# A change to a kernel

A Trainium2 kernel in raw Bass. Each change is traced through the code before it is run; then its result is given, and at the end why.

## The inputs

From the reference program:

~~~python
D_MODEL = 1024
BATCH = 1
SEQ = 256
DEPTH = 2
N_MIXERS = 2
MIX_WIDTH = D_MODEL
MEM_TOKENS = 256
MEM_HEADS = 4
MEM_WIDTH = MIX_WIDTH // 4
MEM_HEAD_DIM = MEM_WIDTH // MEM_HEADS
MAIN_WIDTH = MIX_WIDTH - MEM_WIDTH
ML_HEADS = 4
ML_HEAD_DIM = MAIN_WIDTH // ML_HEADS
ML_CHUNK = 64
CONV_WIDTH = 4
MLA_HEADS = 6
MLA_NOPE = 128
MLA_ROPE = 64
MLA_QK = MLA_NOPE + MLA_ROPE
MLA_V = MAIN_WIDTH // MLA_HEADS
Q_LORA = 384
KV_LORA = 128
ROPE_THETA = 10000.0
Q_BLOCK = 128
D_FF = 3584
N_EXPERTS = 8
TOP_K = 2
EPS = 1e-6
ML_IN = 4 * MAIN_WIDTH + 2 * ML_HEADS + MEM_WIDTH
MLA_IN = Q_LORA + KV_LORA + MLA_ROPE + MEM_WIDTH
kernel_name = "hybrid_mlstm_mla_memory_moe"
_drawn_inputs = setup_inputs
def setup_inputs(seed: int = 0) -> dict:
    key = jax.random.key(seed)
    ks = iter(jax.random.split(key, 48))
    f32 = jnp.float32
    nrm = lambda shape, fan_in: jax.random.normal(next(ks), shape, f32) * fan_in ** -0.5
    gain = lambda n: 1.0 + 0.02 * jax.random.normal(next(ks), (n,), f32)
    x = jax.random.normal(next(ks), (BATCH, SEQ, D_MODEL), f32)
    mem = jax.random.normal(next(ks), (BATCH, MEM_TOKENS, D_MODEL), f32)
    offset = jax.random.randint(next(ks), (BATCH, 1), 0, 1024, dtype=jnp.int32)
    positions = offset + jnp.arange(SEQ, dtype=jnp.int32)[None, :]
    return {
        "x": x, "mem": mem, "positions": positions,
        "mem_norm": gain(D_MODEL), "w_mem_kv": nrm((D_MODEL, 2 * MEM_WIDTH), D_MODEL),
        "ln_mix0": gain(D_MODEL), "w_in0": nrm((D_MODEL, ML_IN), D_MODEL),
        "conv_w0": nrm((CONV_WIDTH, 2 * MAIN_WIDTH), CONV_WIDTH),
        "b_i0": 0.1 * jax.random.normal(next(ks), (ML_HEADS,), f32),
        "b_f0": 3.0 + 0.1 * jax.random.normal(next(ks), (ML_HEADS,), f32),
        "h_norm0": gain(ML_HEAD_DIM), "mq_norm0": gain(MEM_HEAD_DIM), "mk_norm0": gain(MEM_HEAD_DIM),
        "w_out0": nrm((MIX_WIDTH, D_MODEL), MIX_WIDTH),
        "ln_ffn0": gain(D_MODEL), "w_gate0": nrm((D_MODEL, D_FF), D_MODEL),
        "w_up0": nrm((D_MODEL, D_FF), D_MODEL), "w_down0": nrm((D_FF, D_MODEL), D_FF),
        "ln_mix1": gain(D_MODEL), "w_in1": nrm((D_MODEL, MLA_IN), D_MODEL),
        "cq_norm1": gain(Q_LORA), "ckv_norm1": gain(KV_LORA),
        "w_uq1": nrm((Q_LORA, MLA_HEADS * MLA_QK), Q_LORA),
        "w_ukv1": nrm((KV_LORA, MLA_HEADS * (MLA_NOPE + MLA_V)), KV_LORA),
        "q_norm1": gain(MLA_QK), "k_norm1": gain(MLA_QK),
        "mq_norm1": gain(MEM_HEAD_DIM), "mk_norm1": gain(MEM_HEAD_DIM),
        "w_out1": nrm((MIX_WIDTH, D_MODEL), MIX_WIDTH),
        "ln_ffn1": gain(D_MODEL), "w_router1": nrm((D_MODEL, N_EXPERTS), D_MODEL),
        "we_gate1": nrm((N_EXPERTS, D_MODEL, D_FF), D_MODEL),
        "we_up1": nrm((N_EXPERTS, D_MODEL, D_FF), D_MODEL),
        "we_down1": nrm((N_EXPERTS, D_FF, D_MODEL), D_FF),
    }
def setup_inputs(seed=0):
    import zlib
    import numpy as np
    out = dict(_drawn_inputs(seed))
    spreads = {}
    factors = {'mem_norm': 3.296,
     'b_i0': 64.0,
     'mq_norm0': 8.0,
     'mk_norm0': 4.388,
     'ln_mix1': 3.004,
     'cq_norm1': 4.691,
     'ckv_norm1': 3.122,
     'q_norm1': 2.763,
     'k_norm1': 4.873,
     'mq_norm1': 8.0,
     'mk_norm1': 8.0,
     'ln_ffn1': 4.959}
    for name, (base, spread) in spreads.items():
        noise = np.random.default_rng([zlib.crc32(name.encode()), seed]).standard_normal(out[name].shape)
        drawn = base * np.exp(spread * noise) if base else spread * noise
        out[name] = __import__('jax').numpy.asarray(drawn.astype(out[name].dtype))
    for name, factor in factors.items():
        out[name] = (out[name] * factor).astype(out[name].dtype)
    return out
~~~

## The kernel

This version passes the check below. Parts that the changes do not touch are left out, as marked.

~~~python
from contextlib import ExitStack
import concourse.bass as bass
from concourse import mybir
F32 = mybir.dt.float32
F32R = mybir.dt.float32r
I32 = mybir.dt.int32
ALU = mybir.AluOpType
ACT = mybir.ActivationFunctionType
AX = mybir.AxisListType.X
P = 128
EPS = 1e-6
ROPE_THETA = 10000.0
# ... lines 13 to 32 left out
):
    _, S, D = x.shape
    TB = S // P
    KD = D // P
    MH = 4
    MEMW = w_mem_kv.shape[1] // 2
    MD = MEMW // MH
# ... lines 40 to 45 left out
    NOPE = 128
    ROPE = MD
    HALF = ROPE // 2
    QKD = q_norm1.shape[0]
    AH = w_uq1.shape[1] // QKD
    VD = MAIN // AH
    QL = w_uq1.shape[0]
# ... lines 53 to 60 left out
    with ExitStack() as ctx:
        sem_of = {}
        def sem(name):
            if name not in sem_of:
                sem_of[name] = ctx.enter_context(nc.semaphore(name))
            return sem_of[name]
        def sb(name, shape, dt=F32, scope=ctx):
            return scope.enter_context(nc.sbuf_tensor(name, shape, dt))
        B = [ctx.enter_context(nc.psum_tensor(f"bank{i}", [P, 512], F32)) for i in range(8)]
# ... lines 70 to 75 left out
        xr = sb("xr", [P, TB, D])
# ... lines 77 to 79 left out
        before = sb("before", [P, P])
        negmask = sb("negmask", [P, 3, P])
        iota = sb("iota", [P, P])
# ... lines 83 to 92 left out
        q_cs = sb("q_cs", [P, TB, 2, 2, HALF])
        kmT = sb("kmT", [P, 2, S])
        vm = sb("vm", [P, TB, MEMW])
        small = sb("small", [P, 64])
        msmall = sb("msmall", [P, 4, TB * MH])
# ... lines 98 to 103 left out
        G = {name: a for name, (a, _) in rows.items()}
# ... lines 105 to 109 left out
        stat = sb("stat", [P, 5, 40])
# ... lines 111 to 127 left out
        with part:
            c1 = sb("c1", [P, TB, QL + P], scope=part)
            c2 = sb("c2", [P, TB, ROPE + MEMW], scope=part)
            qS = sb("qS", [P, TB, AH, QKD], scope=part)
            kS = sb("kS", [P, TB, AH, NOPE], scope=part)
            vS = sb("vS", [P, TB, AH, VD], scope=part)
            rotq = sb("rotq", [P, TB, AH, ROPE], scope=part)
            rotk = sb("rotk", [P, TB, AH, ROPE], scope=part)
            kr = sb("kr", [P, 4, TB, ROPE], scope=part)
            scr = sb("scr", [P, AH, 384], scope=part)
            qT = sb("qT", [P, AH, S], scope=part)
            kT = sb("kT", [P, AH, S], scope=part)
            qrT = sb("qrT", [P, AH // 2, S], scope=part)
            krT = sb("krT", [P, AH // 2, S], scope=part)
# ... lines 142 to 173 left out
        flat3 = lambda t: t.rearrange("p a b -> p (a b)")
        pT = flat(qS[:, :, :, :]).rearrange("p (h c) -> p h c", h=AH)
        mem_rows = (flat3(decay[:, :, :])[:, 0:D], late[:, :])
        kmTs_0, kmTs_1 = km[:, :, :], c1[:, 0, :].rearrange("p (a s) -> p a s", a=2)
        pm = lambda t, hd: flat3(xr[:, :, :])[:, (t * MH + hd) * S:(t * MH + hd + 1) * S]
        by_block = lambda ap: ap.rearrange("p (t s) -> p t s", t=TB)
        pmT_0 = lambda hd: by_block(flat3(og[:, :, :])[:, hd * 512:(hd + 1) * 512] if hd < 3 else late[:, 0:512])
        pmT_1 = lambda hd: xr[:, :, hd * S:(hd + 1) * S]
# ... lines 182 to 210 left out
        C_OUT1 = C_IN1 + len(chunks)
# ... lines 212 to 238 left out
        N_EARLY = 2 * KD
        N_ROW_DMAS = len(rows) - len(EARLY) + 2 + 4 + 1
        TILE_OUT0, TILE_IN1, TILE_OUT1 = 5, 7, 15
# ... lines 242 to 252 stand in the diff
        tile_bank = lambda t, tb: B[4 + 2 * (t % 2) + tb]
        def copied(t):
            return t + 1 if t <= TILE_OUT0 else t
# ... lines 256 to 259 left out
        def _(sp):
# ... lines 261 to 270 left out
            def small_rows():
                n_dma = 0
                sp.wait_ge(sem("pool_step"), 1)
# ... lines 274 to 279 left out
                for g, vec in ((G_QN, q_norm1), (G_KN, k_norm1)):
                    sp.dma_start(gain_rows[g:g + 1, :], vec.rearrange("(o n) -> o n", o=1)[:, 0:NOPE]).then_inc(
                        sem("rows_here"), 16)
                    n_dma += 1
                for g, vec in ((G_MQ[0], mq_norm0), (G_MQ[1], mq_norm1), (G_MK[0], mk_norm0), (G_MK[1], mk_norm1)):
                    sp.dma_start(gain_rows[g:g + 1, :].rearrange("o (r d) -> o r d", r=2),
                                 vec.rearrange("(o r d) -> o r d", o=1, r=1).to_broadcast([1, 2, MD])).then_inc(
# ... lines 287 to 300 left out
                def step(c, f, last=None, more=more):
                    for w in (gate, up):
                        for j in range(2):
                            fetch(c, UP, w(j, f), more)
                            c += 1
                    if last is not None:
                        for j in range(2):
                            fetch(c, DOWN, down(j, last), more)
                            c += 1
# ... lines 310 to 314 left out
            for c, src in straight.items():
                if c < C_FFN:
                    if c != C_MEM:
                        fetch(c, sizes[c], src)
                    if c == RAW_SLOTS - 1:
                        small_rows()
                        sp.dma_start(qrope_bc[:, :], q_norm1[NOPE:QKD].partition_broadcast(P)).then_inc(
                            sem("tables_here"), 16)
                        sp.dma_start(krope_bc[:, :], k_norm1[NOPE:QKD].partition_broadcast(P)).then_inc(
# ... lines 324 to 365 left out
        def _(pool):
            n = 0
            def step(ins):
                nonlocal n
                n += 1
                ins.then_inc(sem("pool_step"), 1)
            def fill(t, value, pattern, base, cm, op, other):
                step(pool.memset(t, value))
                pool.wait_ge(sem("pool_step"), n)
# ... lines 375 to 379 left out
            pool.wait_ge(sem("pool_step"), n)
# ... lines 381 to 387 left out
            pool.wait_ge(sem("pool_step"), n)
# ... lines 389 to 399 left out
            pool.wait_ge(sem("pool_step"), n)
            pool.memset(small[:, 0:2], 0.0).then_inc(sem("consts_ready"), 1)
            def turn_halves(src, dst, t1, t2, c, s):
# ... lines 403 to 405 left out
                pool.wait_ge(sem("pool_step"), n)
                step(pool.tensor_tensor(dst[:, :, 0:HALF], t1, t2, ALU.subtract))
                pool.wait_ge(sem("pool_step"), n)
                step(pool.tensor_tensor(t1, b, c, ALU.mult))
                step(pool.tensor_tensor(t2, a, s, ALU.mult))
                pool.wait_ge(sem("pool_step"), n)
                return pool.tensor_tensor(dst[:, :, HALF:ROPE], t1, t2, ALU.add)
            pool.wait_ge(sem("tables_here"), 16 * 4)
            pool.wait_ge(sem("rope_ready"), 2)
            pool.wait_ge(sem("tile_evacuated"), copied(TILE_IN1 + 1))
            pool.tensor_tensor(kr[:, 0], k_r, k_r, ALU.mult).then_inc(sem("kr_squared"), 1)
            step(pool.tensor_tensor(kr[:, 1], k_r, krope_bc[:, :].unsqueeze(1).to_broadcast([P, TB, ROPE]), ALU.mult))
# ... lines 418 to 435 stand in the diff
            pool.dma_start(tokens(h_rows), h[:, :, :]).then_inc(sem("h_rows_here"), 16)
            pool.memset(y_out[:, :], 0.0).then_inc(sem("y_cleared"), 1)
            pool.wait_ge(sem("y_cleared"), 1)
# ... lines 439 to 459 left out
        def _(pe):
            def mm(o, a, b, start, stop, **kw):
                return pe.matmul(o, a, b, start=start, stop=stop, skip_group_check=True, **kw)
# ... lines 463 to 517 left out
            def proj(parts, n, ready=None, between=None, rows_first=False, turn_order=(1, 2, 3, 4), inside=None, late=None, behind_first=None):
                t = tiles[0]
                tiles[0] += 1
                if t >= 2:
                    pe.wait_ge(sem("tile_evacuated"), copied(t - 2))
                columns(parts, n, [tile_bank(t, tb) for tb in range(TB)], ready, between, rows_first, turn_order,
                        inside, late, behind_first=behind_first)
            def ukv(i):
                t, c = tiles[0], C_UKV + i
                tiles[0] += 1
                if i < 2:
                    pe.wait_ge(sem("tile_evacuated"), copied(t - 2))
                for half in range(2):
                    pe.wait_ge(lo_ready, 2 * c + half + 1)
                    w = [split_piece(x, c, (2, 256), half) for x in wS]
                    for tb in range(TB):
                        for a, b in TERMS:
                            last = mm(three_banks(t, tb)[:, half * 256:(half + 1) * 256],
                                      xT[a][:, 3, tb * P:(tb + 1) * P], w[b][:, 0, :], (a, b) == (0, 0), (a, b) == TERMS[-1])
                    last.then_inc(piece_used, 1)
# ... lines 538 to 544 stand in the diff
            pe.wait_ge(sem("ident_ready"), 1)
            keep_busy(12, 6)
            for t in range(TB):
                pe.wait_ge(sem(f"mem_here{t}"), 16)
# ... lines 549 to 570 left out
            def gates_turned():
                pe.wait_ge(sem("tile_evacuated"), 1)
# ... lines 573 to 600 left out
            for t in range(4):
# ... lines 602 to 605 left out
                for j in range(2):
# ... lines 607 to 620 left out
                            gates_turned()
                    if (t, j) == (0, 0):
                        rest_turned()
                    if (t, j) == (1, 0):
# ... lines 625 to 634 stand in the diff
                                  kmTs[r, hd // 2, :], True, True)
                    last.then_inc(sem("mem_scores"), 1)
            def mem_turned(layer):
                for hd in range(MH):
                    pe.wait_ge(sem("mem_probs"), MH * layer + hd + 1)
                    for t in range(TB):
                        for mb in range(2):
# ... lines 642 to 653 stand in the diff
            def head_blocks(hd):
                b = QB * (hd // 2)
                if hd % 2 == 0:
                    return (slice(0, P), b), (slice(0, LD - P), b + 1)
                return (slice(LD - P, P), b + 1), (slice(0, P), b + 2)
# ... lines 659 to 668 left out
            def head_sums():
                pe.wait_ge(sem("tile_evacuated"), 3)
                for hd in range(LH):
                    pe.wait_ge(sem("mweights_ready"), hd + 1)
                    bank = B[hd]
                    mm(bank[:, 0:LD + 1], decay[:, hd, 0:P], vA[:, 0, hd, 0:LD + 1], True, True)
                    mm(bank[:, S:S + LD + 1], decay[:, hd, P:S], vA[:, 0, hd, 0:LD + 1], True, False)
                    mm(bank[:, S:S + LD + 1], decay[:, hd, S:S + P], vA[:, 1, hd, 0:LD + 1], False, True).then_inc(
                        sem("mnum_psum"), 1)
            pe.wait_ge(sem("decay_exp"), LH)
# ... lines 679 to 685 stand in the diff
            def block_turned(t):
                pe.wait_ge(sem("rows_added"), t + 1)
                for k in range(KD):
# ... lines 689 to 777 left out
            def c1_turned():
                pe.wait_ge(sem("tile_evacuated"), copied(TILE_IN1))
# ... lines 780 to 784 left out
            pe.wait_ge(sem("tile_evacuated"), copied(TILE_IN1 + 1))
# ... lines 786 to 793 left out
            def heads_turned(src, b, dst):
                for hd in (2 * b, 2 * b + 1):
                    for t in range(TB):
                        last = pe.transpose(dst[:, (hd % 2) * S + t * P:(hd % 2) * S + (t + 1) * P],
                                            src[:, t, hd, 0:NOPE], ident[:, :])
                last.then_inc(sem("headsT_psum"), 1)
            def pair_turned(src, j, dst):
                for t in range(TB):
# ... lines 802 to 820 stand in the diff
                for t in range(TB):
                    dst = bank[:, 0:P] if t == 0 else bank[:, P:P + S]
                    q, k = slice(t * P, (t + 1) * P), slice(0, (t + 1) * P)
                    mm(dst, qT[:, hd, q], kT[:, hd, k], True, False)
                    last = mm(dst, qrT[r, hd // 2, q], krT[r, hd // 2, k], False, True)
                last.then_inc(sem("scores_psum"), 1)
            def probs_turned(hd):
                pe.wait_ge(sem("probs_ready"), hd + 1)
                for i in range(3):
                    last = pe.transpose(B[4 + hd % 4][:, i * P:(i + 1) * P], scr[:, hd, i * P:(i + 1) * P], ident[:, :])
                last.then_inc(sem("pT_psum"), 1)
            def values(hd):
                pe.wait_ge(sem("pT_ready"), hd + 1)
                bank, c = B[(2, 3, 0)[hd // 2]], (hd % 2) * S
                mm(bank[:, c:c + P], vS[:, 0, hd, :], pT[:, hd, 0:P], True, True)
                mm(bank[:, c + P:c + S], vS[:, 0, hd, :], pT[:, hd, P:S], True, False)
                last = mm(bank[:, c + P:c + S], vS[:, 1, hd, :], pT[:, hd, S:S + P], False, True)
                if hd % 2:
                    last.then_inc(sem("xT_psum"), 1)
            def mem_rows_turned():
                for kk in range(2):
                    for t in range(TB):
# ... lines 843 to 873 stand in the diff
            probs_turned(4)
            values(3)
            values(4)
            probs_turned(5)
            proj(full(C_OUT1, 512), 512, ready=22, turn_order=(2, 3, 4, 1), behind_first=lambda: values(5))
            proj(full(C_OUT1 + 2, 512), 512, rows_first=True)
# ... lines 880 to 899 left out
            mm(B[5][:, 2 * NE:3 * NE], ones[:, :], mask[:, 1, :], False, True).then_inc(sem("slots_psum"), 1)
# ... lines 901 to 913 left out
            def turn_next(u):
                pe.wait_ge(sem("onehot_ready"), u + 2)
                pe.wait_ge(sem("turned"), u + 1)
# ... lines 917 to 1046 left out
        def _(act):
            steps = [0]
            def step(ins):
                steps[0] += 1
                ins.then_inc(sem("act_step"), 1)
            def settle():
                act.wait_ge(sem("act_step"), steps[0])
# ... lines 1054 to 1063 left out
            def splits_to(p):
                while done[0] <= p:
                    split_high(done[0], shape_of(done[0] // 2))
                    done[0] += 1
# ... lines 1068 to 1081 left out
            def high_T(nk, base, gain, bank0=0, after=None, k0=0):
                for b in range(nk // 2):
# ... lines 1084 to 1086 left out
                    for kk in range(2):
                        k = 2 * b + kk
                        ins = act.activation(xT_hi[:, k0 + k, :], B[bank0 + b][:, kk * S:(kk + 1) * S], ACT.Copy,
                                             scale=1.0 if gain is None else gains[:, gain + k:gain + k + 1])
# ... lines 1091 to 1093 left out
            act.wait_ge(sem("pool_step"), 1)
# ... lines 1095 to 1127 left out
            ins.then_inc(sem("tile_evacuated"), 1)
            def qk_out(t):
# ... lines 1130 to 1136 left out
                for q in range(QB):
                    b = QB * t + q
                    w = (TAPS - 1) * QKB + b
                    ins = act.activation(qkT[:, b, :], B[2 * (t % 2) + q // 2][:, (q % 2) * S:(q % 2 + 1) * S], ACT.Copy,
                                         scale=convw[:, w:w + 1])
# ... lines 1142 to 1168 left out
            def mem_exps(layer):
                act.wait_ge(sem("mem_bias"), layer + 1)
                for hd in range(MH):
                    for t in range(TB):
                        c = t * MH + hd
                        ins = act.activation(pm(t, hd), B[hd][:, t * S:(t + 1) * S], ACT.Exp,
                                             bias=msmall[:, 1, c:c + 1], scale=msmall[:, 0, c:c + 1],
                                             accum_out=msmall[:, 2, c:c + 1])
                    ins.then_inc(sem("mem_probs"), 1)
            def mem_turned(layer, pmT):
                for hd in range(MH):
                    act.wait_ge(sem("mem_pT_psum"), MH * layer + hd + 1)
                    act.activation(pmT(hd), by_block(B[hd][:, :]), ACT.Copy).then_inc(sem("mem_pT"), 1)
# ... lines 1182 to 1186 left out
                ins.then_inc(sem("tile_evacuated"), 1)
# ... lines 1188 to 1196 left out
                    ins.then_inc(sem("tile_evacuated" if tb else "gate_first"), 1)
# ... lines 1198 to 1225 left out
            def half_sumsq(t, half):
                r = slice(half * 512, (half + 1) * 512)
                sumsq(h[:, t, r], 2 * t + half, xr[:, t, r]).then_inc(sem("sumsq_ready"), 1)
            act.wait_ge(sem("tile_evacuated"), copied(TILE_OUT0))
            for t in range(TB):
                half_sumsq(t, 0)
            for t in range(TB):
                act.wait_ge(sem("rows_added"), t + 1)
                half_sumsq(t, 1)
                for b in range(2):
                    act.wait_ge(sem("xT_psum"), 12 + 2 * t + b + 1)
                    for kk in range(4):
                        k = 4 * b + kk
                        ins = act.activation(xT_hi[:, k, t * P:(t + 1) * P], B[2 * t + b][:, kk * P:(kk + 1) * P], ACT.Copy,
                                             scale=gains[:, G["ffn0"] + k:G["ffn0"] + k + 1])
                    ins.then_inc(sem("xT_hi_ready"), 1)
            rows_added[0] = TB
            def silu_gate(c, more, n):
# ... lines 1244 to 1246 left out
                for tb in range(TB):
                    ins = act.activation(silu_g[:, tb * FC:(tb + 1) * FC], B[tb][:, :], ACT.Silu,
                                         scale=stat[:, 4, 36 + tb:37 + tb])
# ... lines 1250 to 1287 left out
            for tb in range(TB):
                ins = act.activation(c1[:, tb, :], tile_bank(TILE_IN1, tb)[:, :], ACT.Copy,
                                     scale=stat[:, 4, 36 + tb:37 + tb])
            ins.then_inc(sem("tile_evacuated"), 1)
            act.wait_ge(sem("tile_evacuated"), copied(TILE_IN1))
            for n, cols in enumerate((slice(0, QL), slice(QL, QL + P))):
                for tb in range(TB):
                    act.activation(scr[:, 2 * n + tb, 0:cols.stop - cols.start], c1[:, tb, cols],
                                   ACT.Square, accum_out=stat[:, 0, L0 + 2 * n + tb:L0 + 1 + 2 * n + tb]).then_inc(
# ... lines 1297 to 1301 left out
            for tb in range(TB):
                ins = act.activation(c2[:, tb, :], tile_bank(TILE_IN1 + 1, tb)[:, 0:320], ACT.Copy,
                                     scale=stat[:, 4, 36 + tb:37 + tb])
            ins.then_inc(sem("tile_evacuated"), 1)
# ... lines 1306 to 1308 left out
            def ukv_out(i):
                whole(C_UKV + i + 1)
                for part_i, dst in ((0, kS), (1, vS)):
# ... lines 1312 to 1315 left out
                    ins.then_inc(sem("keys_copied" if part_i == 0 else "tile_evacuated"), 1)
            def uq_out(i):
                whole(C_UQ + i + 1)
                for tb in range(TB):
                    ins = act.activation(qS[:, tb, 2 * i:2 * i + 2, :].rearrange("p h d -> p (h d)"),
                                         three_banks(TILE_UQ + i, tb)[:, 0:384], ACT.Copy,
                                         scale=stat[:, 4, L0 + tb:L0 + 1 + tb])
# ... lines 1323 to 1331 stand in the diff
            two = lambda ap: ap.rearrange("p h s -> p (h s)")
            ukv_out(0)
            act.wait_ge(sem("tile_evacuated"), copied(TILE_IN1 + 1))
            act.activation(mq_squares.rearrange("p (t n) -> p t n", t=TB), c2[:, :, ROPE:], ACT.Square).then_inc(
# ... lines 1336 to 1339 left out
            act.activation(qmT[:, :, :].rearrange("p a s -> p (a s)"), B[2][:, :], ACT.Copy).then_inc(sem("qmT_copied"), 1)
            splits_to(2 * C_UQ + 5)
            ukv_out(2)
# ... lines 1343 to 1364 stand in the diff
            def probs_exp(hd):
                act.wait_ge(sem("score_bias"), hd + 1)
                for t in range(TB):
                    c = t * AH + hd
                    part_s = scr[:, hd, 0:P] if t == 0 else scr[:, hd, P:P + S]
# ... lines 1370 to 1381 stand in the diff
            probs_turned(2)
            high_T(2, 22, None, bank0=3, k0=6)
            splits_to(2 * C_OUT1 + 2)
            probs_exp(4)
            probs_turned(3)
# ... lines 1387 to 1395 left out
            act.wait_ge(sem("tile_evacuated"), copied(TILE_OUT1))
            for t in range(TB):
                sumsq(h[:, t, 0:512], 2 * t, xr[:, t, 0:512]).then_inc(sem("sumsq_ready"), 1)
# ... lines 1399 to 1401 left out
            for t in range(TB):
                act.wait_ge(sem("rows_added"), 2 * TB + t + 1)
                sumsq(h[:, t, 512:1024], 2 * t + 1, xr[:, t, 512:1024]).then_inc(sem("sumsq_ready"), 1)
            act.wait_ge(sem("sumsq_ready"), 8 * TB)
            for t in range(TB):
                act.activation(xr[:, t, :], h[:, t, :], ACT.Copy).then_inc(sem("rows_kept"), 1)
            def gathered(u):
                for b in range(2):
                    act.wait_ge(sem("gather_psum"), 2 * u + b + 1)
                    for kk in range(4):
                        k = 4 * b + kk
                        ins = act.activation(xT_hi[:, k, 0:P], B[b][:, kk * P:(kk + 1) * P], ACT.Copy,
                                             scale=gains[:, G["ffn1"] + k:G["ffn1"] + k + 1])
                    ins.then_inc(sem("gather_hi"), 1)
            def e_silu(c, more, n):
# ... lines 1417 to 1419 left out
                act.activation(silu_g[:, 0:FC], B[0][:, :], ACT.Silu, scale=gslot[:, 1:2]).then_inc(sem("esilu_done"), 1)
# ... lines 1421 to 1424 left out
            def keep_gate(u):
                act.wait_ge(sem("slots_known"), u + 1)
                act.activation(gslot[:, :], slot[:, 0:2], ACT.Copy).then_inc(sem("turned"), 1)
            def unit(u, last=False):
# ... lines 1429 to 1432 left out
                act.wait_ge(sem("turned"), u + 1)
# ... lines 1434 to 1466 left out
                for half in range(2):
                    if last and half:
                        act.wait_ge(piece_used, 2 * (C_MOE + FFN_CHUNKS + more))
                    act.activation((ys_hi if last else y_out)[:, half * 512:(half + 1) * 512], B[4 + half][:, :], ACT.Copy,
                                   scale=gslot[:, 0:1]).then_inc(sem("ys_hi" if last else "y_scaled"), 1)
# ... lines 1472 to 1475 left out
            act.activation(rt[:, 8, :, 0:1], rt[:, 7, :, 0:1], ACT.Exp).then_inc(sem("top_exp"), 1)
# ... lines 1477 to 1493 left out
        def _(dve):
            steps = [0]
            def step(ins):
                steps[0] += 1
                ins.then_inc(sem("dve_step"), 1)
            def settle():
                dve.wait_ge(sem("dve_step"), steps[0])
            def chain(ins):
                step(ins)
                settle()
# ... lines 1504 to 1509 left out
            def splits_to(p):
                while done[0] <= p:
                    split_low(done[0], shape_of(done[0] // 2))
                    done[0] += 1
            def variance(n, width, c0=0):
                chain(dve.tensor_scalar(stat[:, 1, c0:c0 + n], stat[:, 0, c0:c0 + n], ROOT_SCALE / width, ROOT_SCALE * EPS,
                                        ALU.mult, ALU.add))
            def rsqrt(n, c0=0):
                v, t, r = stat[:, 1, c0:c0 + n], stat[:, 2, c0:c0 + n], stat[:, 4, c0:c0 + n]
                chain(dve.tensor_scalar(r.bitcast(I32), v.bitcast(I32), -0.5, RSQRT_BITS, ALU.mult, ALU.add))
                chain(dve.tensor_tensor(t, r, r, ALU.mult))
                chain(dve.tensor_tensor(t, t, v, ALU.mult))
                chain(dve.scalar_tensor_tensor(out=t, in0=t, scalar=-10.0 / 3.0, in1=t, op0=ALU.add, op1=ALU.mult))
                chain(dve.scalar_tensor_tensor(out=r, in0=t, scalar=5.0, in1=r, op0=ALU.add, op1=ALU.mult))
                chain(dve.tensor_tensor(t, r, r, ALU.mult))
                chain(dve.scalar_tensor_tensor(out=t, in0=t, scalar=9.0 / 64.0, in1=v, op0=ALU.mult, op1=ALU.mult))
                chain(dve.scalar_tensor_tensor(out=r, in0=t, scalar=-3.0, in1=r, op0=ALU.add, op1=ALU.mult))
# ... lines 1527 to 1581 left out
            dve.wait_ge(sem("tile_evacuated"), 1)
# ... lines 1583 to 1635 left out
            dve.tensor_scalar(kmTs_0, kmT[:, :, :], small[:, 40:41], float(MD) ** -0.5, ALU.mult, ALU.mult).then_inc(
# ... lines 1637 to 1642 left out
            def mem_max(layer):
                for hd in range(MH):
                    dve.wait_ge(sem("mem_scores"), MH * layer + hd + 1)
                    step(dve.tensor_reduce(msmall[:, 3, hd:hd + MH + 1:MH],
                                           B[hd][:, :].rearrange("p (t s) -> p t s", t=TB), AX, ALU.max))
                settle()
                dve.scalar_tensor_tensor(out=msmall[:, 1, :], in0=msmall[:, 3, :], scalar=-1.0, in1=msmall[:, 0, :],
                                         op0=ALU.mult, op1=ALU.mult).then_inc(sem("mem_bias"), 1)
            def mem_out(layer):
                dve.wait_ge(sem("mem_probs"), MH * (layer + 1))
                chain(dve.reciprocal(msmall[:, 3, :], msmall[:, 2, :]))
# ... lines 1654 to 1660 stand in the diff
            splits_to(2 * C_V + 9)
            splits_to(2 * C_V + 11)
            mem_out(0)
# ... lines 1664 to 1695 left out
            def gated(half, t):
                if t:
                    dve.wait_ge(sem("tile_evacuated"), 4 + half)
# ... lines 1699 to 1732 left out
            def rope_tables():
# ... lines 1734 to 1738 left out
                dve.tensor_tensor(q_cs[:, :, 1, 1, :], cos[:, :, :], g1, ALU.mult).then_inc(sem("q_tables"), 1)
            first_rows = [1]
            def add_tile(t, c, half):
# ... lines 1742 to 1751 left out
                if not half:
                    ins.then_inc(sem("tile_evacuated"), 1)
# ... lines 1754 to 1784 left out
            dve.tensor_copy(small[:, 62:63], stat[:, 4, 36:37]).then_inc(sem("ffn_scale"), 1)
# ... lines 1786 to 1819 left out
            for tb in range(TB):
                dve.wait_ge(sem("aT_hi_last"), tb + 1)
                dve.tensor_tensor(xT_lo[:, 0:FB, tb * P:(tb + 1) * P], B[tb][:, :].rearrange("p (q s) -> p q s", q=FB),
                                  F(xT_hi[:, 0:FB, tb * P:(tb + 1) * P]), ALU.subtract).then_inc(sem("aT_last"), 1)
# ... lines 1824 to 1842 left out
            dve.tensor_copy(small[:, 62:63], stat[:, 4, 36:37]).then_inc(sem("mix1_scale"), 1)
# ... lines 1844 to 1848 left out
            dve.tensor_copy(small[:, 62:63], stat[:, 4, L0:L0 + 1]).then_inc(sem("lora_scale"), 1)
# ... lines 1850 to 1854 left out
            dve.tensor_scalar(kmTs_1, kmT[:, :, :], small[:, 61:62], float(MD) ** -0.5, ALU.mult, ALU.mult).then_inc(
                sem("mem_ops_ready"), 1)
            splits_to(2 * C_UQ + 1)
            def key_sums(i):
                dve.wait_ge(sem("keys_copied"), i + 1)
                heads = slice(2 * i, 2 * i + 2)
                sq = k_squares[:, i * 512:(i + 1) * 512].rearrange("p (t h d) -> p t h d", t=TB, h=2)
                chain(dve.tensor_tensor(sq, kS[:, :, heads, :], kS[:, :, heads, :], ALU.mult))
# ... lines 1863 to 1871 stand in the diff
                              ALU.add).then_inc(sem("mq_summed"), 1)
            splits_to(2 * C_UQ + 3)
            key_sums(1)
            dve.wait_ge(sem("kr_squared"), 1)
            step(dve.tensor_reduce(stat[:, 0, 38:40], kr[:, 0], AX, ALU.add))
            splits_to(2 * C_UQ + 5)
            key_sums(2)
# ... lines 1879 to 1886 stand in the diff
            rkv = rk.rearrange("p (t h) -> p t h", t=TB)
            dve.wait_ge(sem("kr_turned"), 1)
            for t in range(TB):
# ... lines 1890 to 1905 stand in the diff
                                       B[(hd + 4) % 8][:, 0:384].rearrange("p (b c) -> p b c", b=3), negmask[:, :, :], ALU.add))
                top = stat[:, 3, 3 * hd:3 * hd + 3]
                chain(dve.tensor_reduce(top, scr[:, hd, :].rearrange("p (b c) -> p b c", b=3), AX, ALU.max))
                chain(dve.tensor_tensor(top[:, 1:2], top[:, 1:2], top[:, 2:3], ALU.max))
                dve.scalar_tensor_tensor(out=small[:, 12 + hd:12 + hd + AH + 1:AH], in0=top[:, 0:2], scalar=-1.0,
                                         in1=small[:, hd:hd + AH + 1:AH], op0=ALU.mult, op1=ALU.mult).then_inc(
                    sem("score_bias"), 1)
            def probs_scaled(hd):
                dve.wait_ge(sem("probs_exp"), hd + 1)
                rs = slice(36 + hd, 36 + hd + AH + 1, AH)
                chain(dve.reciprocal(small[:, rs], small[:, 24 + hd:24 + hd + AH + 1:AH]))
# ... lines 1917 to 1934 stand in the diff
            probs_scaled(4)
            softmax(5)
            low_T(2, 23, None, bank0=2)
            probs_scaled(5)
            low_T(2, 24, None, bank0=3, k0=2)
            splits_to(2 * C_OUT1 + 3)
# ... lines 1941 to 1981 left out
            scale = stat[:, 4, 36:36 + TB]
# ... lines 1983 to 1986 left out
            dve.tensor_tensor(rt[:, 7, :, 0], rt[:, 7, :, 1], scale, ALU.mult).then_inc(sem("top_diff"), 1)
# ... lines 1988 to 2003 left out
            def current(u):
                dve.tensor_copy(cur[:, 0:3, :].unsqueeze(1), tab[:, bass.ds(u, 1), :, :]).then_inc(sem("cur_ready"), 1)
# ... lines 2006 to 2051 left out
                dve.wait_ge(sem("turned"), u + 1)
# ... lines 2053 to 2163 left out
~~~

## The check

Each version is built for the chip and then run in the instruction-level simulator with its race detector on. The run must end, and the outputs must be finite and agree with the reference within bounds. A version can fail by a data race, a semaphore race, a deadlock, NaN or inf, wrong values, a read of memory that it has not written, or a refusal by the build. The simulator fills memory that was never written with NaN and refuses most reads of bytes that still belong to an earlier tile.

## Change 1, to the kernel above

~~~diff
--- before.py
+++ after.py
@@ -242,11 +242,12 @@
         TILE_UKV, TILE_UQ = TILE_IN1 + 2, TILE_IN1 + 5
         H12 = TB * AH
         Q0, MQ0, K0, L0 = 0, H12, H12 + TB * MH, 2 * H12 + TB * MH
-        three_banks = lambda t, tb: B[(6, 4, 0)[(t - TILE_UKV) % 3] + tb]
+        three_banks = lambda t, tb: B[(6, 4, 0, 6, 4, 6)[t - TILE_UKV] + tb]
         q2 = [scr[:, 0:4, :].rearrange("p a b -> p (a b)")[:, i * H12 * ROPE:(i + 1) * H12 * ROPE].rearrange(
             "p (t h a d) -> p t h a d", t=TB, h=AH, a=2) for i in range(2)]
-        q_squares = [flat3(xr[:, :, :])[:, 0:768], flat3(xr[:, :, :])[:, 768:1536],
-                     scr[:, 4:6, :].rearrange("p a b -> p (a b)")]
+        last_pair = scr[:, 4:6, :].rearrange("p a b -> p (a b)")
+        q_squares = [None, (last_pair[:, 0:384], last_pair[:, 384:768]),
+                     (c1[:, 1, 0:384], flat3(c2[:, :, :])[:, 0:384])]
         k_squares = kT[:, :, :].rearrange("p h s -> p (h s)")
         mq_squares = qT[:, :, :].rearrange("p h s -> p (h s)")[:, 0:TB * MEMW]
         k_r = c2[:, :, 0:ROPE]
@@ -418,18 +419,6 @@
             pool.wait_ge(sem("pool_step"), n)
             turn_halves(kr[:, 1], kr[:, 2], kr[:, 3, :, 0:HALF], kr[:, 3, :, HALF:], cos[:, :, :],
                         sin[:, :, :]).then_inc(sem("kr_turned"), 1)
-            pool.wait_ge(sem("q_tables"), 1)
-            for t in range(3):
-                heads = slice(2 * t, 2 * t + 2)
-                pool.wait_ge(sem("tile_evacuated"), copied(TILE_UQ + t))
-                for i in range(2):
-                    for tb in range(TB):
-                        step(pool.tensor_tensor(q2[i][:, tb, heads], qS[:, tb, heads, NOPE:].rearrange(
-                            "p h (a d) -> p h a d", a=2), q_cs[:, tb, i].unsqueeze(1).to_broadcast([P, 2, 2, HALF]), ALU.mult))
-                pool.wait_ge(sem("pool_step"), n)
-                step(pool.tensor_tensor(rotq[:, :, heads, 0:HALF], q2[0][:, :, heads, 0], q2[0][:, :, heads, 1], ALU.subtract))
-                pool.tensor_tensor(rotq[:, :, heads, HALF:ROPE], q2[1][:, :, heads, 0], q2[1][:, :, heads, 1],
-                                   ALU.add).then_inc(sem("q_turned"), 1)
             tokens = lambda rows: rows[0:S, :].rearrange("(b p) d -> p b d", p=P)
             pool.wait_ge(sem("rows_added"), 3 * TB)
             pool.dma_start(tokens(x_rows), h[:, :, :]).then_inc(sem("x_rows_here"), 16)
@@ -538,7 +527,7 @@
             def uq(i):
                 t = tiles[0]
                 tiles[0] += 1
-                pe.wait_ge(sem("tile_evacuated"), copied(t - 3))
+                pe.wait_ge(sem("tile_evacuated"), copied(t - (2 if i == 2 else 3)))
                 columns([(C_UQ + i, (3, 384), range(3))], 384, [three_banks(t, tb) for tb in range(TB)])
             def full(c, n):
                 return [(c, (KD // 2, n), range(0, 4)), (c + 1, (KD // 2, n), range(4, 8))]
@@ -625,10 +614,10 @@
                         keys_turned()
                     if (t, j) == (1, 1):
                         peaks()
-            def mem_scores(layer, kmTs):
+            def mem_scores(layer, kmTs, heads=range(MH)):
                 pe.wait_ge(sem("qk_copied"), 4)
                 pe.wait_ge(sem("mem_ops_ready"), layer + 1)
-                for hd in range(MH):
+                for hd in heads:
                     r = slice(MD * (hd % 2), MD * (hd % 2) + MD)
                     for t in range(TB):
                         last = mm(B[hd][:, t * S:(t + 1) * S], qmT[r, hd // 2, t * P:(t + 1) * P],
@@ -642,12 +631,12 @@
                             last = pe.transpose(B[hd][:, (t * 2 + mb) * P:(t * 2 + mb + 1) * P],
                                                 pm(t, hd)[:, mb * P:(mb + 1) * P], ident[:, :])
                     last.then_inc(sem("mem_pT_psum"), 1)
-            def mem_sums(layer, pmT):
+            def mem_sums(layer, pmT, bank):
                 for hd in range(MH):
                     pe.wait_ge(sem("mem_pT"), MH * layer + hd + 1)
                     for t in range(TB):
                         for mb in range(2):
-                            last = mm(B[0][:, (t * MH + hd) * MD:(t * MH + hd + 1) * MD],
+                            last = mm(bank[:, (t * MH + hd) * MD:(t * MH + hd + 1) * MD],
                                       pmT(hd)[:, t, mb * P:(mb + 1) * P],
                                       vm[:, mb, hd * MD:(hd + 1) * MD], mb == 0, mb == 1)
                 last.then_inc(sem("mem_out_psum"), 1)
@@ -679,7 +668,7 @@
             proj(full(C_V, 384), 384, between=lambda: mem_scores(0, kmTs_0))
             pe.wait_ge(sem("kmT_ready"), 1)
             proj(full(C_V + 2, 384), 384, between=lambda: mem_turned(0))
-            mem_sums(0, pmT_0)
+            mem_sums(0, pmT_0, B[0])
             proj(full(C_V + 4, 384), 384, between=head_scores, late=head_sums)
             proj(full(C_V + 6, 384), 384, rows_first=True)
             transpose_rows(lambda t, k: y[:, t, k * P:(k + 1) * P], KD, after=("y_ready", 0))
@@ -802,19 +791,22 @@
                     last = pe.transpose(dst[:, t * P:(t + 1) * P],
                                         src[:, t, 2 * j:2 * j + 2, :].rearrange("p h d -> p (h d)"), ident[:, :])
                 return last
-            pe.wait_ge(sem("tile_evacuated"), copied(TILE_UQ))
+            pe.wait_ge(sem("qmT_copied"), 1)
+            pe.wait_ge(sem("tile_evacuated"), copied(TILE_UQ + 1))
             heads_turned(qS, 0, B[3])
-            pe.wait_ge(sem("qmT_copied"), 1)
+            heads_turned(qS, 1, B[2])
+            mem_scores(1, kmTs_1, (0, 1))
             pe.wait_ge(sem("k_ready"), 1)
-            heads_turned(kS, 0, B[2])
-            pe.wait_ge(sem("tile_evacuated"), copied(TILE_UQ + 1))
-            pair_turned(rotk, 0, B[5][:, 0:S])
-            pair_turned(rotk, 1, B[5][:, S:2 * S]).then_inc(sem("headsT_psum"), 1)
-            pe.wait_ge(sem("q_turned"), 2)
-            pair_turned(rotq, 0, B[4][:, 0:S])
-            pair_turned(rotq, 1, B[4][:, S:2 * S]).then_inc(sem("headsT_psum"), 1)
-            heads_turned(qS, 1, B[7])
-            heads_turned(kS, 1, B[6])
+            heads_turned(kS, 0, B[4])
+            heads_turned(kS, 1, B[5])
+            pe.wait_ge(sem("tile_evacuated"), copied(TILE_UQ + 2))
+            pair_turned(rotk, 0, B[6][:, 0:S])
+            pair_turned(rotk, 1, B[6][:, S:2 * S]).then_inc(sem("headsT_psum"), 1)
+            pe.wait_ge(sem("headsT_ready"), 2)
+            mem_scores(1, kmTs_1, (2, 3))
+            pe.wait_ge(sem("q_turned"), 1)
+            pair_turned(rotq, 0, B[7][:, 0:S])
+            pair_turned(rotq, 1, B[7][:, S:2 * S]).then_inc(sem("headsT_psum"), 1)
             def scores(hd):
                 bank = B[(hd + 4) % 8]
                 r = slice(ROPE * (hd % 2), ROPE * (hd % 2) + ROPE)
@@ -843,31 +835,30 @@
                         last = pe.transpose(B[3][:, kk * S + t * P:kk * S + (t + 1) * P],
                                             y[:, t, MAIN + kk * P:MAIN + (kk + 1) * P], ident[:, :])
                 last.then_inc(sem("xT_psum"), 1)
-            pe.wait_ge(sem("headsT_ready"), 4)
+            pe.wait_ge(sem("headsT_ready"), 6)
             scores(0)
             scores(1)
+            scores(2)
+            mem_turned(1)
+            scores(3)
+            for hd in range(MH):
+                pe.wait_ge(sem("mem_pT"), MH + hd + 1)
             heads_turned(kS, 2, B[2])
-            pe.wait_ge(sem("tile_evacuated"), copied(TILE_UQ + 2))
             heads_turned(qS, 2, B[3])
-            pe.wait_ge(sem("q_turned"), 3)
+            pe.wait_ge(sem("q_turned"), 2)
             pair_turned(rotk, 2, B[0][:, 0:S])
             pair_turned(rotq, 2, B[0][:, S:2 * S]).then_inc(sem("headsT_psum"), 1)
-            pe.wait_ge(sem("headsT_ready"), 6)
-            scores(2)
+            mem_sums(1, pmT_1, B[1])
+            probs_turned(0)
             pe.wait_ge(sem("headsT_ready"), 10)
-            mem_scores(1, kmTs_1)
-            scores(3)
-            probs_turned(0)
-            mem_turned(1)
+            scores(4)
+            values(0)
             probs_turned(1)
-            mem_sums(1, pmT_1)
-            values(0)
             values(1)
             pe.wait_ge(sem("mem_added"), 2)
-            scores(4)
+            scores(5)
             mem_rows_turned()
             probs_turned(2)
-            scores(5)
             probs_turned(3)
             pe.wait_ge(sem("xT_ready"), 23)
             values(2)
@@ -1323,9 +1314,15 @@
                 ins.then_inc(sem("tile_evacuated"), 1)
             def q_squared(i):
                 act.wait_ge(sem("tile_evacuated"), copied(TILE_UQ + i))
-                act.activation(q_squares[i].rearrange("p (t n) -> p t n", t=TB),
-                               qS[:, :, 2 * i:2 * i + 2, :].rearrange("p t h d -> p t (h d)"), ACT.Square).then_inc(
-                    sem("q_squared"), 1)
+                for tb in range(TB):
+                    if i == 0:
+                        for hd in (0, 1):
+                            ins = act.activation(last_pair[:, (2 * tb + hd) * QKD:(2 * tb + hd + 1) * QKD], qS[:, tb, hd, :],
+                                                 ACT.Square, accum_out=stat[:, 0, Q0 + tb * AH + hd:Q0 + tb * AH + hd + 1])
+                    else:
+                        ins = act.activation(q_squares[i][tb], qS[:, tb, 2 * i:2 * i + 2, :].rearrange("p h d -> p (h d)"),
+                                             ACT.Square)
+                ins.then_inc(sem("q_squared"), 1)
             def turned(dst, src, n, **kw):
                 act.wait_ge(sem("headsT_psum"), n)
                 act.activation(dst, src, ACT.Copy, **kw).then_inc(sem("headsT_ready"), 1)
@@ -1343,22 +1340,22 @@
             uq_out(0)
             q_squared(0)
             uq_out(1)
-            q_squared(1)
-            act.activation(small[:, 63:64], iota[:, 0:1], ACT.Exp)
             uq_out(2)
             act.wait_ge(sem("mq_summed"), 1)
             turned(two(qT[:, 0:2, :]), B[3][:, :], 1, scale=small[:, 60:61])
-            turned(two(kT[:, 0:2, :]), B[2][:, :], 2)
-            turned(two(krT[:, 0:2, :]), B[5][:, :], 3)
-            turned(two(qrT[:, 0:2, :]), B[4][:, :], 4)
+            turned(two(qT[:, 2:4, :]), B[2][:, :], 2, scale=small[:, 60:61])
+            turned(two(kT[:, 0:2, :]), B[4][:, :], 3)
+            turned(two(kT[:, 2:4, :]), B[5][:, :], 4)
+            turned(two(krT[:, 0:2, :]), B[6][:, :], 5)
+            q_squared(1)
+            turned(two(qrT[:, 0:2, :]), B[7][:, :], 6)
+            act.activation(small[:, 63:64], iota[:, 0:1], ACT.Exp)
             q_squared(2)
-            turned(two(qT[:, 2:4, :]), B[7][:, :], 5, scale=small[:, 60:61])
-            turned(two(kT[:, 2:4, :]), B[6][:, :], 6)
-            splits_to(2 * C_OUT1)
-            turned(two(kT[:, 4:6, :]), B[2][:, :], 7)
-            turned(two(qT[:, 4:6, :]), B[3][:, :], 8, scale=small[:, 60:61])
-            turned(krT[:, 2, :], B[0][:, 0:S], 9)
-            turned(qrT[:, 2, :], B[0][:, S:2 * S], 9)
+            def last_pair_turned():
+                turned(two(kT[:, 4:6, :]), B[2][:, :], 7)
+                turned(two(qT[:, 4:6, :]), B[3][:, :], 8, scale=small[:, 60:61])
+                turned(krT[:, 2, :], B[0][:, 0:S], 9)
+                turned(qrT[:, 2, :], B[0][:, S:2 * S], 9)
             def probs_turned(hd):
                 act.wait_ge(sem("pT_psum"), hd + 1)
                 act.activation(pT[:, hd, :], B[4 + hd % 4][:, 0:384], ACT.Copy).then_inc(sem("pT_ready"), 1)
@@ -1370,12 +1367,14 @@
                     ins = act.activation(part_s, part_s, ACT.Exp, bias=small[:, 12 + c:13 + c], scale=small[:, c:c + 1],
                                          accum_out=small[:, 24 + c:25 + c])
                 ins.then_inc(sem("probs_exp"), 1)
+            mem_exps(1)
+            mem_turned(1, pmT_1)
             probs_exp(0)
+            last_pair_turned()
             probs_exp(1)
-            mem_exps(1)
             probs_turned(0)
-            mem_turned(1, pmT_1)
             probs_exp(2)
+            splits_to(2 * C_OUT1)
             probs_turned(1)
             splits_to(2 * C_OUT1 + 1)
             probs_exp(3)
@@ -1654,7 +1653,7 @@
                 dve.wait_ge(sem("mem_out_psum"), layer + 1)
                 dve.tensor_tensor(
                     y[:, :, MAIN:].rearrange("p t (h d) -> p t h d", h=MH),
-                    B[0][:, :].rearrange("p (t h d) -> p t h d", t=TB, h=MH),
+                    B[layer][:, :].rearrange("p (t h d) -> p t h d", t=TB, h=MH),
                     msmall[:, 3, :].rearrange("p (t h) -> p t h", t=TB).unsqueeze(3).to_broadcast([P, TB, MH, MD]),
                     ALU.mult).then_inc(sem("mem_added"), 1)
             mem_max(0)
@@ -1863,9 +1862,21 @@
                 step(dve.tensor_reduce(stat[:, 0, K0:K0 + H12].rearrange("p (t h) -> p t h", t=TB)[:, :, heads], sq, AX, ALU.add))
             def query_sums(i):
                 dve.wait_ge(sem("q_squared"), i + 1)
-                step(dve.tensor_reduce(
-                    stat[:, 0, Q0:Q0 + H12].rearrange("p (t h) -> p t h", t=TB)[:, :, 2 * i:2 * i + 2],
-                    q_squares[i].rearrange("p (t h d) -> p t h d", t=TB, h=2), AX, ALU.add))
+                if i > 0:
+                    for tb in range(TB):
+                        c = Q0 + tb * AH + 2 * i
+                        step(dve.tensor_reduce(stat[:, 0, c:c + 2], q_squares[i][tb].rearrange("p (h d) -> p h d", h=2), AX,
+                                               ALU.add))
+            def queries_rotated(heads):
+                n = heads.stop - heads.start
+                for i in range(2):
+                    for tb in range(TB):
+                        step(dve.tensor_tensor(q2[i][:, tb, heads], qS[:, tb, heads, NOPE:].rearrange(
+                            "p h (a d) -> p h a d", a=2), q_cs[:, tb, i].unsqueeze(1).to_broadcast([P, n, 2, HALF]), ALU.mult))
+                settle()
+                step(dve.tensor_tensor(rotq[:, :, heads, 0:HALF], q2[0][:, :, heads, 0], q2[0][:, :, heads, 1], ALU.subtract))
+                dve.tensor_tensor(rotq[:, :, heads, HALF:ROPE], q2[1][:, :, heads, 0], q2[1][:, :, heads, 1],
+                                  ALU.add).then_inc(sem("q_turned"), 1)
             key_sums(0)
             dve.wait_ge(sem("mq_squared"), 1)
             dve.tensor_reduce(stat[:, 0, MQ0:MQ0 + TB * MH], mq_squares.rearrange("p (n d) -> p n d", n=TB * MH), AX,
@@ -1879,8 +1890,10 @@
             settle()
             kss = stat[:, 0, K0:K0 + H12].rearrange("p (t h) -> p t h", t=TB)
             chain(dve.tensor_tensor(kss, kss, stat[:, 0, 38:40].unsqueeze(2).to_broadcast([P, TB, AH]), ALU.add))
+            dve.wait_ge(sem("mq_summed"), 1)
+            variance(TB * MH, MD, MQ0)
             variance(H12, QKD, K0)
-            rsqrt(H12, K0)
+            rsqrt(TB * MH + H12, MQ0)
             rk = stat[:, 4, K0:K0 + H12]
             kv = kS[:, :, :, :].rearrange("p t h d -> p (t h) d")
             step(dve.tensor_tensor(kv, kv, rk.unsqueeze(2).to_broadcast([P, H12, NOPE]), ALU.mult))
@@ -1890,16 +1903,17 @@
                 ins = dve.tensor_tensor(rotk[:, t], kr[:, 2, t, :].unsqueeze(1).to_broadcast([P, AH, ROPE]),
                                         rkv[:, t].unsqueeze(2).to_broadcast([P, AH, ROPE]), ALU.mult)
             ins.then_inc(sem("k_ready"), 1)
+            dve.wait_ge(sem("q_tables"), 1)
+            dve.wait_ge(sem("tile_evacuated"), copied(TILE_UQ + 1))
+            queries_rotated(slice(0, 4))
+            chain(dve.tensor_copy(msmall[:, 0, :], stat[:, 4, MQ0:MQ0 + TB * MH]))
+            mem_max(1)
             for i in range(3):
                 query_sums(i)
             settle()
-            dve.wait_ge(sem("mq_summed"), 1)
             variance(H12, QKD, Q0)
-            variance(TB * MH, MD, MQ0)
-            rsqrt(H12 + TB * MH, Q0)
-            step(dve.tensor_copy(msmall[:, 0, :], stat[:, 4, MQ0:MQ0 + TB * MH]))
+            rsqrt(H12, Q0)
             chain(dve.tensor_scalar(small[:, 0:H12], stat[:, 4, Q0:Q0 + H12], float(QKD) ** -0.5, None, ALU.mult))
-            splits_to(2 * C_OUT1)
             def softmax(hd):
                 dve.wait_ge(sem("scores_psum"), hd + 1)
                 chain(dve.tensor_tensor(scr[:, hd, :].rearrange("p (b c) -> p b c", b=3),
@@ -1917,18 +1931,18 @@
                 step(dve.tensor_scalar(scr[:, hd, 0:P], scr[:, hd, 0:P], small[:, 36 + hd:37 + hd], None, ALU.mult))
                 dve.tensor_scalar(scr[:, hd, P:P + S], scr[:, hd, P:P + S], small[:, 36 + AH + hd:37 + AH + hd], None,
                                   ALU.mult).then_inc(sem("probs_ready"), 1)
-            dve.wait_ge(sem("q_turned"), 3)
             softmax(0)
             softmax(1)
+            queries_rotated(slice(4, 6))
             probs_scaled(0)
-            mem_max(1)
+            softmax(2)
             probs_scaled(1)
-            softmax(2)
             softmax(3)
-            splits_to(2 * C_OUT1 + 1)
             probs_scaled(2)
             mem_out(1)
+            splits_to(2 * C_OUT1)
             probs_scaled(3)
+            splits_to(2 * C_OUT1 + 1)
             softmax(4)
             low_T(2, 22, None, bank0=3, k0=6)
             splits_to(2 * C_OUT1 + 2)
~~~

### Trace

**Step 1: inventory, in diff order.**
- Constants: `three_banks` becomes the table (6,4,0,6,4,6). `q_squares` moves to `last_pair` (scr rows 4 and 5), `c1[:, 1, 0:384]` and flat `c2` 0:384. `q2` stays on `scr[:, 0:4, :]`.
- Pool: the query rotation loop and its waits are removed.
- PE `uq`: the third tile waits `copied(t - 2)`.
- PE `mem_scores` gains `heads`, `mem_sums` gains `bank`, and layer 0 passes B[0].
- PE turning section: reordered over B[2] to B[7], with `mem_scores(1)` in two halves. `headsT_psum` 1 to 6 are reassigned and `q_turned` is awaited at 1.
- PE attention section: scores 0 to 3, `mem_turned(1)`, last pair into B[2], B[3], B[0], `mem_sums` into B[1], `q_turned` awaited at 2.
- ACT `q_squared`: per tb, with `accum_out` into `stat` for i=0. The `turned` calls are reordered and `last_pair_turned` is new.
- ACT tail: `mem_exps(1)` and `mem_turned(1)` come before `probs_exp(0)`; the splits move.
- DVE `mem_out`: reads `B[layer]`. `query_sums` works per tb, and `queries_rotated` is new.
- DVE: `variance`/`rsqrt` regrouped, `mem_max(1)` earlier, `queries_rotated(slice(4, 6))` between `softmax(1)` and `probs_scaled(0)`.

**Step 2: banks of the tiles.** UKV 0,1,2 use 6/7, 4/5, 0/1. UQ 0,1,2 use 6/7, 4/5, 6/7. UQ 2 reuses UQ 0's banks and waits `copied(t - 2)`, which is UQ 0's evacuation. UQ 0 and UQ 1 wait t-3, which is UKV 0 and UKV 1. The banks match the waits.

**Step 3: the turning section.** Could `mem_scores(1, kmTs_1, (0, 1))` write B[0] and B[1] while UKV 2 is being read? PE has just waited `copied(TILE_UQ + 1)`, later in the evacuation count than UKV 2. Queries go to B[3] and B[2], keys to B[4] and B[5] after UQ 1's evacuation, and rotk/rotq to B[6] and B[7] after UQ 2's. Heads 2 and 3 of the memory scores reuse B[2] and B[3] after `headsT_ready` reaches 2, meaning both query copies are finished.

**Step 4: counts.** `headsT_psum` gives qS0=1, qS1=2, kS0=3, kS1=4, rotk=5, rotq=6. ACT waits 1,2,3,4,5,6 with the same banks: B[3], B[2], B[4], B[5], B[6], B[7]. The last pair gives kS2=7, qS2=8, rot=9, and the four ACT copies bring `headsT_ready` to 10, which PE awaits before `scores(4)`.

**Step 5: is there a circular wait?** DVE increments `q_turned` to 1 before `mem_max(1)`, and `mem_max(1)` needs eight `mem_scores`. Heads 2 and 3 need `headsT_ready` 2, which ACT reaches after `mq_summed`, set earlier by DVE. Then `query_sums` needs `q_squared` 3. ACT reaches that after `turned` 6, which needs `q_turned` 1 and no later DVE work. The PE wait for `q_turned` 2 needs DVE to finish `softmax(0)`, `softmax(1)` and the second rotation, which need only scores 0 and 1. PE's `mem_pT` waits need ACT's `mem_exps(1)`, and `mem_bias` 2 is already set by then. No cycle shows.

**Step 6: statistics.** Q0=0, MQ0=12, K0=20, L0=32. `variance(8, 64, 12)` and `variance(12, 192, 20)` feed `rsqrt(20, 12)`, covering 12 to 31. The queries use 0 to 11. For i=0, ACT accumulates columns 0, 1, 6 and 7. `query_sums(1)` and `(2)` fill 2,3,8,9 and 4,5,10,11. All twelve are written, and the `q_squared` wait orders ACT's part.

**Step 7: new homes of the squares.** `q_squared(2)` overwrites `c2` columns holding `k_r`. It follows `turned` 5, whose rotk transposes followed `k_ready`, which followed `kr_turned` from Pool, so the `k_r` reads seen are over. `kmTs_1` is `c1[:, 0, :]`, while the squares use `c1[:, 1, ...]`. No overlap.

**Step 8: where does `q2` lie, and when?** AH = 1152/192 = 6, H12 = 12, ROPE = 64, so each `q2[i]` has 768 columns of the flat first four scr rows of 384. Its order is (t h a d) with t stride 384 and h stride 64. Heads 4 and 5 therefore occupy columns 256 to 383 inside each 384-column block:
- `q2[0][:, 0, 4:6]` is `scr[:, 0, 256:384]`.
- `q2[0][:, 1, 4:6]` is `scr[:, 1, 256:384]`.
- `q2[1]` gives `scr[:, 2, 256:384]` and `scr[:, 3, 256:384]`.

The first call, with `slice(0, 4)`, runs before any softmax, so it finds those rows free of scores. The second call does not.

**Step 9: the second call against `softmax(0)`.** DVE runs `softmax(0)`, which writes all of `scr[:, 0, :]` and increments `score_bias` to 1. `softmax(1)` then fills `scr[:, 1, :]`. `queries_rotated(slice(4, 6))` follows at once, and its first product lands on `scr[:, 0, 256:384]`, the second key block of head 0's second query block.

ACT's `probs_exp(0)` waits `score_bias` 1, then for t=1 reads and writes `part_s = scr[:, hd, P:P + S]`, which is columns 128 to 383 of that row. The two accesses share columns 256 to 383.

**Step 10: does any wait order them?** Between `softmax(1)` and the rotation DVE has none. Inside `queries_rotated` the only wait is `settle()`, on `dve_step`, DVE's own counter. `softmax(1)` waits `scores_psum` 2, which PE raises without any dependence on `probs_exp`. The first wait on `probs_exp` is in `probs_scaled(0)`, after the rotation. In the other direction, ACT's wait for `score_bias` covers only the softmax. The old `dve.wait_ge(sem("q_turned"), 3)` kept all `q2` use ahead of every softmax, and it was removed. Row 1 holds head 1's scores, and the rotation overwrites them too, before `probs_exp(1)`.

**Step 11: effect on values.** ACT has the memory exps and copies before `probs_exp(0)`, so the rotation may well come first; the exp would then take rotation products as scores. If the exp came first, its results would be overwritten before `probs_scaled(0)`. Either order damages heads 0 and 1. For rows 2 and 3, `softmax(2)` and `softmax(3)` write later on DVE, and the rotation's reads precede them through the `settle()` that the chain in `probs_scaled(0)` makes.

**Step 12: remaining places.** `scores(5)` uses B[1] after `mem_added` 2, matching `mem_sums` into B[1] and `B[layer]` in `mem_out`. The last pair's B[2] and B[3] follow all four `mem_pT`. `scores(4)` uses B[0] after `headsT_ready` 10. DVE `tensor_tensor` on SBUF operands is legal, and all start at partition 0.

**Step 13: weighing.** No build refusal or deadlock shows. The unordered overlap on `scr[:, 0, 256:384]` between DVE's rotation and ACT's `probs_exp(0)` exists on every schedule. Wrong values would follow too, but the race detector should meet the conflict first. The forecast is a data race.

Verdict before the run: it fails with a data race (chance of passing: 3 in 100).

### Result

The version failed with a data race.

~~~text
RaceCondition: Single-core race (core 0)
WRITE(scr) without proper synchronization with prior op WRITE(scr) which is Activation instruction #373, but this WRITE is only synchronized with Activation instructions through #359.
Prior Instruction I-5682 : ACT Activation out=[dt.float32@scr_set+128:[[2304, 128], [1, 256]], dt.float32@small_set+30:[[64, 128], [1, 1]]] in=[dt.float32@scr_set+128:[[2304, 128], [1, 256]], dt.float32@small_set+18:[[64, 128], [1, 1]], dt.float32@small_set+6:[[64, 128], [1, 1]], 0] func=ActivationFunctionType.Exp  update:S[probs_exp]++1
Current Instruction I-7651 : DVE TensorTensor out=[dt.float32@scr_set+256:[[2304, 128], [1, 128]]] in=[dt.float32@qS_set+896:[[2304, 128], [192, 2], [1, 64]], dt.float32@q_cs_set:[[256, 128], [0, 2], [1, 64]]] op=AluOpType.mult  update:S[dve_step]++1
~~~

## Trying a fix

Steps 8 to 10 found this fault. The current write, DVE I-7651 at `scr_set+256`, is the first product for heads 4 and 5. The prior write, ACT I-5682 with `update:S[probs_exp]++1`, is `probs_exp(0)`. DVE is synchronized only through #359, not #373. A repair must finish all `q2` use before `softmax(0)`, which also clears row 1.

~~~diff
--- before.py
+++ after.py
@@ -1912,4 +1912,5 @@
                 query_sums(i)
             settle()
+            queries_rotated(slice(4, 6))
             variance(H12, QKD, Q0)
             rsqrt(H12, Q0)
@@ -1932,7 +1933,7 @@
                 dve.tensor_scalar(scr[:, hd, P:P + S], scr[:, hd, P:P + S], small[:, 36 + AH + hd:37 + AH + hd], None,
                                   ALU.mult).then_inc(sem("probs_ready"), 1)
+            dve.wait_ge(sem("q_turned"), 2)
             softmax(0)
             softmax(1)
-            queries_rotated(slice(4, 6))
             probs_scaled(0)
             softmax(2)
~~~

`query_sums(2)` has waited for `q_squared` 3, so the third query tile is in `qS` when the moved rotation reads it. The chains of `variance` and the wait for `q_turned` 2 end its reads before the softmaxes; `score_bias` then orders each exp after it. No count changes, and the rotation needs nothing from the scores, so no cycle appears. The main risk is a later fault in the reordered attention or weight splits that this race hid. Chance of passing: 82 in 100.

The patched version passed the check.

The run met no race, deadlock or wrong value in the simulator on the paths it executed; the patched version was not run on a chip. The patch cures the fault and gives up the last pair's rotation behind the first two softmaxes. "A repair must finish all `q2` use before `softmax(0)`" is too strong: products placed outside `scr` would also do. The `q_turned` wait was not tested alone.

## Why change 1 failed

The deciding rule, that accesses by two engines to the same memory need a semaphore order where at least one of them writes, rests on the Trainium skill's overview. In the earlier kernel Pool finished all `q2` use before DVE passed `dve.wait_ge(sem("q_turned"), 3)` and started any softmax. A chip would be harmed (not run): by the code, either order leaves rotation products in scores or probabilities.

The trace in hindsight. Steps 8 to 10 decided it, and for head 0 they hold. So does the recount: AH 6, H12 12, 768 columns per `q2[i]`, MQ0 12, K0 20, L0 32, `headsT_ready` 10.

The message confirms the pair for head 0. The head 1 overlap in step 10 was not reported; by the code it is an ordered overwrite, since `last_pair_turned` stands before `probs_exp(1)` and waits for `headsT_psum` 9, which follows `q_turned` 2, and the patched version removes it too. The damage in step 11 follows from the code; no run tested it apart from the race. The passing run of the patched version agrees with the closures on banks, counts and circular waits in steps 2 to 6 and 12, in the simulator only.

To carry over. When scratch work that lives inside another buffer moves later or to another engine, work out which columns each new call touches. Check that waits order it against every other engine's conflicting use of them, and that it overwrites no value still needed. The removed wait (here `q_turned` at 3) may have been what kept the two uses apart.
